# A change to a kernel

A Trainium2 kernel in Tile. Each change is traced through the code before it is run; then its result is given, and at the end why.

## The inputs

From the reference program:

~~~python
D_MODEL = 2048
BATCH = 1
SEQ = 256
DEPTH = 2
N_MIXERS = 2
ATT_GROUPS = ((128, 1), (512, 4), (2048, 16))
N_GROUPS = len(ATT_GROUPS)
HEAD_DIM = 128
HEADS_PER_GROUP = D_MODEL // HEAD_DIM
ATT_WIDTH = HEADS_PER_GROUP * HEAD_DIM
A_IN_COLS = 3 * N_GROUPS * ATT_WIDTH + ATT_WIDTH
BLOCK = 128
N_BUCKETS = 32
MAX_DISTANCE = 2048
CONV_WIDTH = 31
CONV_CH = D_MODEL
B_IN_COLS = 3 * CONV_CH
EPS = 1e-6
N_A = (DEPTH + 1) // 2
N_B = DEPTH // 2
kernel_name = "hybrid_dilated_attn_conformer_conv"
_drawn_inputs = setup_inputs
def setup_inputs(seed: int = 0) -> dict:
    key = jax.random.key(seed)
    ks = jax.random.split(key, 16)
    f32 = jnp.float32
    nrm = lambda k, shape, scale: jax.random.normal(k, shape, f32) * scale
    return {
        "x": nrm(ks[0], (BATCH, SEQ, D_MODEL), 1.0),
        "norm_g": 1.0 + nrm(ks[1], (DEPTH, D_MODEL), 0.02),
        "rel_bias": nrm(ks[2], (N_BUCKETS, N_GROUPS * HEADS_PER_GROUP), 0.3),
        "a_w_in": nrm(ks[3], (N_A, D_MODEL, A_IN_COLS), D_MODEL ** -0.5),
        "a_q_gain": 1.0 + nrm(ks[4], (N_A, N_GROUPS, HEAD_DIM), 0.02),
        "a_k_gain": 1.0 + nrm(ks[5], (N_A, N_GROUPS, HEAD_DIM), 0.02),
        "a_w_out": nrm(ks[6], (N_A, ATT_WIDTH, D_MODEL), ATT_WIDTH ** -0.5),
        "b_w_in": nrm(ks[7], (N_B, D_MODEL, B_IN_COLS), D_MODEL ** -0.5),
        "b_b_in": nrm(ks[8], (N_B, B_IN_COLS), 0.02),
        "b_conv_w": nrm(ks[9], (N_B, CONV_WIDTH, CONV_CH), CONV_WIDTH ** -0.5),
        "b_conv_b": nrm(ks[10], (N_B, CONV_CH), 0.02),
        "b_ln_g": 1.0 + nrm(ks[11], (N_B, CONV_CH), 0.02),
        "b_ln_b": nrm(ks[12], (N_B, CONV_CH), 0.02),
        "b_w_out": nrm(ks[13], (N_B, CONV_CH, D_MODEL), CONV_CH ** -0.5),
        "b_b_out": nrm(ks[14], (N_B, D_MODEL), 0.02),
    }
def setup_inputs(seed=0):
    import zlib
    import numpy as np
    out = dict(_drawn_inputs(seed))
    spreads = {}
    factors = {'norm_g': 4.993,
     'a_q_gain': 8.0,
     'a_k_gain': 8.0,
     'b_b_in': 5.621,
     'b_conv_b': 11.226,
     'b_ln_g': 28.649,
     'b_ln_b': 28.76,
     'b_b_out': 23.864}
    for name, (base, spread) in spreads.items():
        noise = np.random.default_rng([zlib.crc32(name.encode()), seed]).standard_normal(out[name].shape)
        drawn = base * np.exp(spread * noise) if base else spread * noise
        out[name] = __import__('jax').numpy.asarray(drawn.astype(out[name].dtype))
    for name, factor in factors.items():
        out[name] = (out[name] * factor).astype(out[name].dtype)
    return out
~~~

## The kernel

This version passes the check below. Parts that the changes do not touch are left out, as marked.

~~~python
import math
from contextlib import ExitStack
import numpy as np
import concourse.bass as bass
import concourse.tile as tile
from concourse import mybir
from concourse.masks import make_identity
from concourse._compat import with_exitstack
F32 = mybir.dt.float32
F32R = mybir.dt.float32r
AF = mybir.ActivationFunctionType
ALU = mybir.AluOpType
AX = mybir.AxisListType
P = 128
D = 2048
S = 256
KT = D // P
NH = 16
NG = 3
DILATION = (1, 4, 16)
WINDOW = (128, 512, 2048)
NSET = 8
CG = 5
TAPS = 31
EPS = 1e-6
NEG = -1.0e30
N_BUCKETS = 32
MAX_DISTANCE = 2048
V_G0, V_G1, V_QG, V_KG, V_BIN = 0, 16, 32, 35, 38
V_CB, V_LG, V_LB, V_BO, V_CW = 86, 102, 118, 134, 150
V_N = V_CW + KT * TAPS
# ... lines 32 to 38 stand in the diff
    bpool = ctx.enter_context(tc.tile_pool(name="bpool", bufs=1))
    dram = ctx.enter_context(tc.tile_pool(name="dram", bufs=1, space=bass.MemoryType.DRAM))
    psum = ctx.enter_context(tc.tile_pool(name="psum", bufs=1, space=bass.MemoryType.PSUM))
# ... lines 42 to 51 stand in the diff
    N_ALL = N_VI + 2 * KT
    LEAD = 3
# ... lines 54 to 76 stand in the diff
        return nc.vector if n % 3 == 1 else nc.gpsimd
    staged = {}
    def new_chunk(n):
        raw = wpool.tile([P, 1024], F32, tag="raw", name=f"raw{n}")
        hi = wpool.tile([P, 1024], F32R, tag="hi", name=f"hi{n}")
        lo = wpool.tile([P, 1024], F32R, tag="lo", name=f"lo{n}")
        staged[n] = hi, lo
        return raw, hi, lo
    def stage(n):
        raw, hi, lo = new_chunk(n)
        if n < 8:
            xr = load_x(n)
        nc.sync.dma_start(raw, source(n))
        nc.scalar.copy(hi, raw)
        if n < 8:
            split_x(n, xr)
        low_engine(n).tensor_tensor(lo, raw, hi.bitcast(F32), op=ALU.subtract)
    vec = cpool.tile([P, V_N], F32, name="vec")
    ident = cpool.tile([P, P], F32, name="ident")
    ones = cpool.tile([P, 1], F32, name="ones")
    nhalf = cpool.tile([P, 4], F32, name="nhalf")
    nc.gpsimd.memset(ones, 1.0)
    nc.gpsimd.memset(nhalf, -0.5)
    def rsqrt_mean(dst, src, count, n):
        nc.gpsimd.tensor_scalar(dst, src, 1.0 / count, EPS, op0=ALU.mult, op1=ALU.add)
        nc.gpsimd.tensor_tensor(dst, dst, nhalf[:, :n], op=ALU.pow)
    xh = bpool.tile([P, KT, S], F32R, tag="xh", name="xh")
    xl = bpool.tile([P, KT, S], F32R, tag="xl", name="xl")
    mixed = {}
    def open_mixed():
        mixed["h"] = bpool.tile([P, NH, S], F32R, tag="yh", name="yh")
        mixed["l"] = bpool.tile([P, NH, S], F32R, tag="yl", name="yl")
    ph1 = ExitStack()
    apool = ph1.enter_context(tc.tile_pool(name="apool", bufs=1))
# ... lines 111 to 114 left out
    def x_split(k, xr):
        g0 = vec[:, V_G0 + k:V_G0 + k + 1]
        nc.scalar.activation(xh[:, k, :], xr, AF.Copy, scale=g0)
        nc.vector.scalar_tensor_tensor(xl[:, k, :], xr, g0, xh[:, k, :].bitcast(F32), op0=ALU.mult, op1=ALU.subtract)
    def load_first():
        xr = apool.tile([P, 2, S], F32, tag="sc", name="xr0", bufs=2)
        raw, hi, lo = new_chunk(0)
        for i in range(2):
            sl = slice(i * 512, (i + 1) * 512)
            nc.sync.dma_start(raw[:, sl], source(0)[:, sl])
            nc.scalar.dma_start(xr[:, i:i + 1], x_perm[:, i:i + 1, :])
            if i == 0:
                nc.scalar.dma_start(vec[:, :V_HEAD], vecs[:, :V_HEAD])
        warm_up()
        for i in range(2):
            sl = slice(i * 512, (i + 1) * 512)
            nc.scalar.copy(hi[:, sl], raw[:, sl])
            x_split(i, xr[:, i, :])
            nc.vector.tensor_tensor(lo[:, sl], raw[:, sl], hi[:, sl].bitcast(F32), op=ALU.subtract)
    def load_x(c):
        xr = apool.tile([P, 2, S], F32, tag=("sc", "pr")[c % 2], name=f"xr{c}", bufs=2)
# ... lines 136 to 140 left out
    def load_tokens(i):
        if i == 0:
            mixed["x"] = bpool.tile([P, 4, D // 2], F32, tag="yh", name="x_tok")
        nc.sync.dma_start(mixed["x"][:, i, :], x_tok[i])
    def token_squares(i):
        xt = mixed["x"][:, i, :]
        nc.scalar.activation(xt, xt, AF.Square, accum_out=ssx[:, i % 2, i // 2:i // 2 + 1])
    def warm_up():
        ps = t_tile("ps_warm")
        for i in range(20):
            nc.tensor.transpose(ps[:, (i % 4) * P:(i % 4 + 1) * P], ident, ident)
        e = cpool.tile([P, 4], F32, name="e_warm")
        nc.scalar.activation(e, nhalf, AF.Exp)
    def token_sums(ps, c0, src):
        for b in range(2):
            nc.tensor.matmul(ps[:, c0 + b:c0 + b + 1], lhsT=src[:, b * P:(b + 1) * P], rhs=ones, start=True, stop=True)
# ... lines 157 to 159 left out
    def first_norm():
        mixed.clear()
        st = cpool.tile([P, 2], F32, name="st_r0")
        nc.vector.tensor_tensor(st, ssx[:, :, 0], ssx[:, :, 1], op=ALU.add)
        rsqrt_mean(r0, st, D, 2)
        nc.gpsimd.tensor_scalar(r0h, r0, 0.5, 0.0, op0=ALU.mult, op1=ALU.add)
        nc.vector.scalar_tensor_tensor(gqk, vec[:, V_QG:V_QG + NG], P ** -0.5, vec[:, V_KG:V_KG + NG],
                                       op0=ALU.mult, op1=ALU.mult)
        nc.sync.dma_start(vec[:, V_HEAD:], vecs[:, V_HEAD:])
    btab = dram.tile([NH, 4096], F32, name="btab")
    brow = {}
    def bias_load(f):
        if f == 0:
            brow["rb"] = apool.tile([N_BUCKETS, NG * NH], F32, name="rb")
            nc.sync.dma_start(brow["rb"], rel)
            brow["oh"] = apool.tile([N_BUCKETS, 1024], F32, tag="bt", name="oh", bufs=2)
            brow["row"] = apool.tile([NH, 1024], F32, tag="bt", name="row", bufs=2)
            brow["oh_r"] = apool.tile([N_BUCKETS, 1024], F32R, tag="pp", name="oh_r", bufs=1)
        nc.sync.dma_start(brow["oh"], onehot[:, f * 1024:(f + 1) * 1024])
        nc.sync.dma_start(brow["row"], bass.AP(tensor=maskrow.tensor, offset=maskrow.offset + f * 1024,
                                               ap=[[0, NH], [1, 1024]]))
    def bias_split(f):
        if f == 0:
            brow["hi"] = apool.tile([N_BUCKETS, NG * NH], F32R, name="rb_hi")
            brow["lo"] = apool.tile([N_BUCKETS, NG * NH], F32R, name="rb_lo")
            nc.scalar.copy(brow["hi"], brow["rb"])
            nc.vector.tensor_tensor(brow["lo"], brow["rb"], brow["hi"].bitcast(F32), op=ALU.subtract)
        nc.scalar.copy(brow["oh_r"], brow["oh"])
    def bias_rows(f, half):
        ps = t_tile(f"ps_b{f}_{half}")
        for g, c0, c1 in (((0, 0, 512),), ((1, 0, 256), (2, 256, 512)))[half]:
            for i, part in enumerate(("hi", "lo")):
                nc.tensor.matmul(ps[:NH, c0:c1], lhsT=brow[part][:, g * NH:(g + 1) * NH],
                                 rhs=brow["oh_r"][:, half * 512 + c0:half * 512 + c1], start=i == 0, stop=i == 1)
        row = brow["row"][:, half * 512:(half + 1) * 512]
        nc.vector.tensor_tensor(row, ps[:NH, :], row, op=ALU.add)
# ... lines 196 to 204 left out
    def load_bias(head):
        bt = apool.tile([P, 2, 512], F32, tag="bt", name=f"bt{head}", bufs=2)
        base = btab[:, :]
        for f in range(4):
            src = bass.AP(tensor=base.tensor, offset=base.offset + head * 4096 + f * 1024,
# ... lines 210 to 214 left out
    def project(n):
        hi, lo = staged.pop(n)
        cg, kc = divmod(n, 8)
        if kc == 0:
            acc_a[cg] = [acc_tile(f"acc{cg}_{b}") for b in range(2)]
        acc = acc_a[cg]
        order = [(b, p) for b in range(2) for p in range(3)]
        if n < 8:
            order.sort(key=lambda x: x[1])
        for i in range(2):
            k = kc * 2 + i
            wh, wl = hi[:, i * 512:(i + 1) * 512], lo[:, i * 512:(i + 1) * 512]
            for b, p in order:
                sl = slice(b * P, (b + 1) * P)
# ... lines 229 to 237 left out
    def qk_sums(hs, g):
        acc = acc_a[hs * CG + g]
        for b in range(2):
            n = f"{hs}_{g}_{b}"
            sq = apool.tile([P, 4, P], F32, tag="sq", name=f"sq{n}", bufs=2)
# ... lines 243 to 249 left out
    def qk_norm(hs, g):
        acc = acc_a.pop(hs * CG + g)
# ... lines 252 to 256 left out
    def qk_turn(hs, g, b):
        ps = t_tile(f"psq{hs}_{g}_{b}").rearrange("p (c d) -> p c d", c=4)
# ... lines 259 to 262 left out
    def qk_split(hs, g, b):
# ... lines 264 to 266 left out
        ps = sets[hs].pq.pop((g, b))
        sl = slice(b * P, (b + 1) * P)
        qh, ql, kh, kl = qk[:, 0:2, 0, sl], qk[:, 0:2, 1, sl], qk[:, 2:4, 0, sl], qk[:, 2:4, 1, sl]
        nc.scalar.copy(qh, ps[:, 0:2])
        nc.scalar.activation(kh, ps[:, 2:4], AF.Copy, scale=gqk[:, g:g + 1])
        nc.vector.tensor_tensor(ql, ps[:, 0:2], qh.bitcast(F32), op=ALU.subtract)
        nc.vector.scalar_tensor_tensor(kl, ps[:, 2:4], gqk[:, g:g + 1], kh.bitcast(F32), op0=ALU.mult, op1=ALU.subtract)
    def v_split(hs, part, width):
        acc = acc_a[hs * CG + 3 + part]
        out_ = []
        for b in range(2):
            vh = apool.tile([P, width], F32R, tag=f"vh{part}", name=f"vh{hs}_{part}_{b}", bufs=2)
            vl = apool.tile([P, width], F32R, tag=f"vl{part}", name=f"vl{hs}_{part}_{b}", bufs=2)
            nc.scalar.activation(vh, acc[b][:, :width], AF.Copy, scale=r0[:, b:b + 1])
            nc.vector.scalar_tensor_tensor(vl, acc[b][:, :width], r0[:, b:b + 1], vh.bitcast(F32),
                                           op0=ALU.mult, op1=ALU.subtract)
            out_.append((vh, vl))
        if part == 0:
            sets[hs].v01 = out_
        else:
            sets[hs].v2 = out_
    def z_take(hs):
        acc = acc_a.pop(hs * CG + 4)
        sets[hs].zs = []
        for b in range(2):
            zs = apool.tile([P, S], F32, tag="zs", name=f"zs{hs}_{b}", bufs=2)
            nc.scalar.activation(zs, acc[b][:, 256:512], AF.Copy, scale=r0h[:, b:b + 1])
            sets[hs].zs.append(zs)
    def z_gate(hs, b):
        zs = sets[hs].zs[b]
        e = apool.tile([P, S], F32, tag="e", name=f"e{hs}_{b}", bufs=2)
        nc.scalar.activation(e, zs, AF.Tanh)
        nc.vector.scalar_tensor_tensor(zs, e, 1.0, zs, op0=ALU.add, op1=ALU.mult)
    class Unit:
        pass
    def scores(u):
        sl = slice(u.b * P, (u.b + 1) * P)
        u.ps = bank("s", f"s{u.n}", 1)
        u.py = t_tile(f"sy{u.n}").rearrange("p (g c k) -> p g c k", g=2, c=2)
        q, k = u.set.qk[0][:, u.h], u.set.qk[0][:, 2 + u.h]
        for n, (i, j) in enumerate(((0, 0), (0, 1), (1, 0))):
            nc.tensor.matmul(u.ps[:, :S], lhsT=q[:, i, sl], rhs=k[:, j, :], start=n == 0, stop=n == 2)
        for g in range(2):
            q, k = u.set.qk[1 + g][:, u.h], u.set.qk[1 + g][:, 2 + u.h]
            nc.tensor.matmul(u.py[:, g], lhsT=q[:, 0, sl], rhs=k[:, :, sl], start=True, stop=False, skip_group_check=True)
            nc.tensor.matmul(u.py[:, g, 0, :], lhsT=q[:, 1, sl], rhs=k[:, 0, sl], start=False, stop=True,
                             skip_group_check=True)
    def softmax(u):
        sc = apool.tile([P, 512], F32, tag="sc", name=f"sc{u.n}", bufs=2)
        u.m = apool.tile([P, 4], F32, tag="m", name=f"m{u.n}", bufs=4)
        bias = biases[u.head][:, u.b, :].rearrange("p (s i) -> p s i", s=8)[:, :, ::-1]
        s8 = sc.rearrange("p (s i) -> p s i", s=8)
        s4 = sc[:, S:].rearrange("p (g k) -> p g k", g=2)
        nc.vector.tensor_tensor(s8[:, 0:4], u.ps[:, :S].rearrange("p (s i) -> p s i", s=4), bias[:, 0:4], op=ALU.add)
        nc.vector.tensor_tensor(s8[:, 4:8].rearrange("p (g s) i -> p g s i", g=2),
                                u.py[:, :, 0, :].rearrange("p g (s i) -> p g s i", s=2),
                                bias[:, 4:8].rearrange("p (g s) i -> p g s i", g=2), op=ALU.add)
        nc.vector.tensor_tensor(s4, s4, u.py[:, :, 1, :], op=ALU.add)
        nc.vector.tensor_reduce(u.m[:, 1:2], sc, op=ALU.max, axis=AX.X, negate=True)
        u.pr = apool.tile([P, 4, P], F32, tag="pr", name=f"pr{u.n}", bufs=2)
        nc.scalar.activation(u.pr.rearrange("p a b -> p (a b)"), sc, AF.Exp, bias=u.m[:, 1:2], accum_out=u.m[:, 2:3])
    def weigh(u):
        nc.vector.reciprocal(u.m[:, 3:4], u.m[:, 2:3])
        zs = u.set.zs[u.b][:, u.h * P:(u.h + 1) * P]
        nc.vector.tensor_scalar(zs, zs, u.m[:, 3:4], None, op0=ALU.mult)
    def turn(u):
        u.pt = t_tile(f"pt{u.n}").rearrange("p (c q) -> p c q", c=4)
        for c in range(4):
            nc.tensor.transpose(u.pt[:, c, :], u.pr[:, c, :], ident)
    def split(u):
        if u.b == 0:
            u.set.pp[u.h] = apool.tile([P, 4, 4, P], F32R, tag="pp", name=f"pp{u.n}", bufs=1)
        pp = u.set.pp[u.h]
        hi, lo = pp[:, :, 1 + u.b, :], pp[:, :, 3 * u.b, :]
        nc.scalar.copy(hi, u.pt)
        nc.vector.tensor_tensor(lo, u.pt, hi.bitcast(F32), op=ALU.subtract)
    def values(st, h):
        pp, v01, v2 = st.pp.pop(h), st.v01, st.v2
        st.po = bank("o", f"o{st.hs}_{h}", 1)
        po = st.po
        cs = slice(h * P, (h + 1) * P)
        for i in range(2):
            vh, vl = v01[i]
            nc.tensor.matmul(po, lhsT=vh[:, cs], rhs=pp[:, i, :, :], start=i == 0, stop=False, skip_group_check=True)
            nc.tensor.matmul(po[:, P:3 * P], lhsT=vl[:, cs], rhs=pp[:, i, 1:3, :], start=False, stop=False,
                             skip_group_check=True)
        for b in range(2):
            q0 = (1 + b) * P
            for i, ((vh, vl), col) in enumerate(((v01[b], 2 + h), (v2[b], h))):
                cs = slice(col * P, (col + 1) * P)
                nc.tensor.matmul(po[:, 2 * b * P:2 * (b + 1) * P], lhsT=vh[:, cs], rhs=pp[:, 2 + i, 2 * b:2 * b + 2, :],
                                 start=False, stop=False, skip_group_check=True)
                nc.tensor.matmul(po[:, q0:q0 + P], lhsT=vl[:, cs], rhs=pp[:, 2 + i, 1 + b, :],
                                 start=False, stop=i == 1, skip_group_check=True)
    def gated(st, h):
        po = st.po.rearrange("p (c q) -> p c q", c=4)
        xs = apool.tile([P, 2, P], F32, tag="xs", name=f"xs{st.hs}_{h}", bufs=1)
        st.y = apool.tile([P, 2, P], F32, tag="y", name=f"y{st.hs}_{h}", bufs=2)
        nc.scalar.copy(xs, po[:, 0:4:3, :])
        nc.vector.tensor_tensor(st.y, po[:, 1:3, :], xs, op=ALU.add)
        nc.vector.tensor_tensor(st.y, st.y, st.gz.pop(h), op=ALU.mult)
    def y_split(st, h):
        head = 2 * st.hs + h
        src = st.y.rearrange("p b (f i) -> p (b f) i", f=2)
        if not mixed:
            open_mixed()
        hi = mixed["h"][:, head, :].rearrange("p (i f) -> p f i", f=4)
        lo = mixed["l"][:, head, :].rearrange("p (i f) -> p f i", f=4)
        nc.scalar.copy(hi, src)
        nc.vector.tensor_tensor(lo, src, hi.bitcast(F32), op=ALU.subtract)
    def z_turn(st, h):
        st.pz[h] = t_tile(f"pz{st.hs}_{h}")
        for b in range(2):
            nc.tensor.transpose(st.pz[h][:, b * P:(b + 1) * P], st.zs[b][:, h * P:(h + 1) * P], ident)
    def z_put(st, h):
        st.gz[h] = apool.tile([P, 2, P], F32, tag="gz", name=f"gz{st.hs}_{h}", bufs=2)
        nc.scalar.copy(st.gz[h].rearrange("p b q -> p (b q)"), st.pz.pop(h)[:, :2 * P])
    for hs in range(NSET):
        n0 = hs * CG * 8
        last = hs == NSET - 1
        for h in range(2):
            at(n0 + 34 + 2 * h, load_bias, 2 * hs + h)
        for g in range(NG):
            e = n0 + g * 8 + 7
            if e == 7:
                at(e + 4, first_norm)
                e += 4
            at(e + 1, qk_sums, hs, g)
            at(e + 3, qk_norm, hs, g)
            late = 2 * (hs > 0 and g == 0)
            at(e + late + 4, qk_turn, hs, g, 0)
            at(e + late + 5, qk_split, hs, g, 0)
            at(e + 3 * late // 2 + 5, qk_turn, hs, g, 1)
            at(e + 3 * late // 2 + 6, qk_split, hs, g, 1)
        at(n0 + 32, v_split, hs, 0, 512)
        e = n0 + 39
        at(e + 1 - last, v_split, hs, 1, 256)
        at(e + 1 - last, z_take, hs)
        at(e + 2 + last, z_gate, hs, 0)
        at(e + 3 + 2 * last, z_gate, hs, 1)
        for i in range(4):
            u = Unit()
            u.set, u.h, u.b, u.head, u.n = sets[hs], i // 2, i % 2, 2 * hs + i // 2, f"{hs}_{i}"
            t = e + 1 + 2 * i if last else e + 3 + 3 * i
            for dt, fn in ((0, scores), (1, softmax), (2, weigh), (3, turn), (4, split)):
                at(t + dt, fn, u)
            if u.b == 1:
                at(t + 5, values, sets[hs], u.h)
                if last and u.h == 0:
                    t += 2
                at(t + 4, z_turn, sets[hs], u.h)
                at(t + 5, z_put, sets[hs], u.h)
# ... lines 419 to 548 stand in the diff
        before = [i for i, x in enumerate(line) if x[0] == ("merge", j - 2)]
        first = (("first", j), 0.0, conv_first, (j, u, cw, c))
        if before:
            line.insert(before[0] + 1, first)
        else:
            conv_first(j, u, cw, c)
        for t in range(2, TAPS):
# ... lines 556 to 563 stand in the diff
        nc.vector.scalar_tensor_tensor(c[t % 2], u[:, t:t + S], vec[:, cw + t:cw + t + 1], c[t % 2],
                                       op0=ALU.mult, op1=ALU.add)
    def conv_merge(j, c):
        half = f.pool.tile([P, S], F32, tag="half", name=f"half{j}", bufs=2)
        if j <= HALF_J:
            nc.scalar.copy(half, c[1])
        else:
# ... lines 571 to 619 stand in the diff
        nc.vector.tensor_tensor(vv, st[:, :2], st[:, :2], op=ALU.mult)
        nc.vector.tensor_tensor(vv, st[:, 2:4], vv, op=ALU.subtract)
        f.rn = f.pool.tile([P, 4], F32, name="rn")
        rsqrt_mean(f.rn[:, :2], vv, 1, 2)
# ... lines 624 to 642 stand in the diff
    def norm_silu(q):
        for i in range(2):
            j = 2 * q + i
            nc.scalar.activation(f.nq[q][:, i, :], f.nq[q][:, i, :], AF.Silu, scale=vec[:, V_LG + j:V_LG + j + 1],
                                 bias=vec[:, V_LB + j:V_LB + j + 1])
    def norm_gate(q):
        js = slice(2 * q, 2 * q + 2)
        nc.vector.tensor_tensor(f.nq[q], f.nq[q], f.gate[:, js, :], op=ALU.mult)
    def norm_high(q):
        js = slice(2 * q, 2 * q + 2)
        nc.scalar.copy(f.bh[:, js, :], f.nq[q])
# ... lines 654 to 697 stand in the diff
        stage(n)
    for n in range(N_ALL):
        f.n = n
        if n + LEAD < N_ALL:
            stage(n + LEAD)
        if n < N_A:
            project(n)
        elif n < N_WO:
            project_out(n, N_A, mixed["h"], mixed["l"], "wo")
        elif n < N_VI:
            project_b(n)
        else:
            project_out(n, N_VI, f.bh, f.bl, "vo")
# ... lines 711 to 717 stand in the diff
    ratio = np.log(d / np.float32(half)).astype(np.float32) / np.float32(math.log(MAX_DISTANCE / half))
    large = half + (ratio * np.float32(N_BUCKETS - half)).astype(np.int32)
    return np.where(dist < half, dist, np.minimum(large, N_BUCKETS - 1))
def _bias_constants():
    onehot = np.zeros((N_BUCKETS, 4, 8, 128), np.float32)
    mask = np.full((4, 8, 128), NEG, np.float32)
    for f in range(4):
        for s in range(8):
            g = 0 if s < 4 else 1 if s < 6 else 2
            fk = s if s < 4 else 2 * (f // 2) + s % 2
            dil, win = DILATION[g], WINDOW[g]
            for j in range(127):
                dist = 4 * (j - 63) + f - fk
                if dist >= 0 and dist % dil == 0 and dist <= win:
# ... lines 732 to 743 stand in the diff
    from concourse.bass_utils import run_bass_kernel_spmd as _run
    a = {k: np.asarray(v) for k, v in inputs.items()}
    x = a["x"][0]
# ... lines 747 to 753 stand in the diff
        cols(a["norm_g"][0]), cols(a["norm_g"][1]), a["a_q_gain"][0].T, a["a_k_gain"][0].T,
        cols(a["b_b_in"][0]), cols(a["b_conv_b"][0]), cols(a["b_ln_g"][0]), cols(a["b_ln_b"][0]),
        cols(a["b_b_out"][0]),
        a["b_conv_w"][0].reshape(TAPS, KT, P).transpose(2, 1, 0).reshape(P, KT * TAPS)], axis=1)
    arrays["rel"] = a["rel_bias"]
    arrays["onehot"], arrays["maskrow"] = _bias_constants()
    w = a["a_w_in"][0].reshape(D, 10, NSET, 2 * P)
    order = [0, 1, 3, 4, 6, 7, 2, 5, 8, 9]
    w = np.stack([w[:, o] for o in order], axis=2)
# ... lines 763 to 778 stand in the diff
~~~

## The check

Each version is built for the chip and then run in the instruction-level simulator with its race detector on. The run must end, and the outputs must be finite and agree with the reference within bounds. A version can fail by a data race, a semaphore race, a deadlock, NaN or inf, wrong values, a read of memory that it has not written, or a refusal by the build. The simulator fills memory that was never written with NaN and refuses most reads of bytes that still belong to an earlier tile. Tile gives a tile its slot at its first write; tiles of one tag take their slots in the order in which the code first writes them, while other ready work may be reordered; a deadlock over slots is found when the kernel is built.

## Change 1, to the kernel above

~~~diff
--- before.py
+++ after.py
@@ -32,7 +32,7 @@
 V_HEAD = V_BIN
 @with_exitstack
 def hybrid_kernel(ctx: ExitStack, tc: tile.TileContext, x_perm, x_tok, x_nat, vecs, rel, onehot, maskrow,
-                  w_in, w_out, v_in, v_out, out):
+                  w_in, w_out, v_in, v_out, b_out, out):
     nc = tc.nc
     cpool = ctx.enter_context(tc.tile_pool(name="cpool", bufs=1))
     wpool = ctx.enter_context(tc.tile_pool(name="wpool", bufs=5))
@@ -42,10 +42,16 @@
     ctx.enter_context(tc.manual_schedule())
     def bank(tag, name, bufs):
         return psum.tile([P, 512], F32, tag=tag, name=name, bufs=bufs)
+    turns = {"acc": 0, "t": 0}
+    ring = [0, 1, 2, 3]
     def acc_tile(name):
-        return bank("acc", name, 4)
-    def t_tile(name):
-        return bank("t", name, 2)
+        turns["acc"] += 1
+        return bank(f"acc{ring[turns['acc'] % len(ring)]}", name, 1)
+    def t_tile(name, i=None):
+        if i is None:
+            turns["t"] += 1
+            i = turns["t"] % 2
+        return bank(f"t{i}", name, 1)
     N_A = NSET * CG * 8
     N_WO = N_A + 2 * KT
     N_VI = N_WO + 6 * KT
@@ -54,23 +60,18 @@
     steps = {}
     def at(n, fn, *args):
         steps.setdefault(n, []).append((fn, args))
-    units, z_next = [], 0
-    for j in range(KT):
-        units += [2 * j, 2 * j + 1]
-        if j % 2 and j > 2:
-            units.append(32 + z_next)
-            z_next += 1
-    units += [32 + j for j in range(z_next, KT)]
+    NGLU = 8
+    NB = 12
     def source(n):
         if n < N_A:
             return w_in[n]
         if n < N_WO:
             return w_out[n - N_A]
         if n < N_VI:
-            return v_in[2 * units[(n - N_WO) // 2] + (n - N_WO) % 2]
+            return v_in[n - N_WO]
         return v_out[n - N_VI]
     def low_engine(n):
-        if n < N_WO + 8:
+        if n < N_WO + 12:
             return nc.gpsimd if N_A + 3 <= n < N_A + 16 else nc.vector
         if n < N_VI - 3:
             return nc.gpsimd
@@ -419,130 +420,155 @@
                 at(t + 6 - (last and u.h == 0), gated, sets[hs], u.h)
                 at(t + 7 - (last and u.h == 0), y_split, sets[hs], u.h)
     oacc = {}
+    def three(acc, xh_, xl_, wh, wl, first, last):
+        nc.tensor.matmul(acc, lhsT=xh_, rhs=wh, start=first, stop=False)
+        nc.tensor.matmul(acc, lhsT=xl_, rhs=wh, start=False, stop=False)
+        nc.tensor.matmul(acc, lhsT=xh_, rhs=wl, start=False, stop=last)
+    def pair(accs, hi, lo, kc, mh, ml, blocks_first):
+        order = [(i, b) for i in range(2) for b in range(2)]
+        if blocks_first:
+            order.sort(key=lambda x: x[1])
+        for i, b in order:
+            k, cs, ts = 2 * kc + i, slice(i * 512, (i + 1) * 512), slice(b * P, (b + 1) * P)
+            three(accs[b], mh[:, k, ts], ml[:, k, ts], hi[:, cs], lo[:, cs], k == 0, k == KT - 1)
     def project_out(n, n0, mh, ml, tag):
         hi, lo = staged.pop(n)
         m = n - n0
         if m < KT:
             if m == 0:
-                oacc["w"] = [acc_tile(f"{tag}w{i}") for i in range(4)]
-            for ct in range(8):
-                acc = oacc["w"][ct // 2][:, (ct % 2) * S:(ct % 2 + 1) * S]
-                wh, wl = hi[:, ct * P:(ct + 1) * P], lo[:, ct * P:(ct + 1) * P]
-                nc.tensor.matmul(acc, lhsT=wh, rhs=mh[:, m, :], start=m == 0 and ct % 2 == 0, stop=False,
-                                 skip_group_check=True)
-                nc.tensor.matmul(acc, lhsT=wh, rhs=ml[:, m, :], start=False, stop=False, skip_group_check=True)
-                nc.tensor.matmul(acc, lhsT=wl, rhs=mh[:, m, :], start=False, stop=m == KT - 1, skip_group_check=True)
-                oacc[ct] = acc
-        else:
-            ct, half = 8 + (m - KT) // 2, m % 2
-            if half == 0:
-                oacc[ct] = acc_tile(f"{tag}{ct}")[:, :S]
-            products(oacc[ct], hi, lo, half, mh, ml)
-    def products(acc, hi, lo, half, mh, ml):
-        for i in range(8):
-            k = half * 8 + i
-            wh, wl = hi[:, i * P:(i + 1) * P], lo[:, i * P:(i + 1) * P]
-            nc.tensor.matmul(acc, lhsT=wh, rhs=mh[:, k, :], start=k == 0, stop=False)
-            nc.tensor.matmul(acc, lhsT=wh, rhs=ml[:, k, :], start=False, stop=False)
-            nc.tensor.matmul(acc, lhsT=wl, rhs=mh[:, k, :], start=False, stop=k == KT - 1)
+                for cg in range(2):
+                    oacc[cg] = [acc_tile(f"{tag}{cg}_{b}") for b in range(2)]
+            for cg in range(2):
+                cs = slice(cg * 512, (cg + 1) * 512)
+                for b in range(2):
+                    ts = slice(b * P, (b + 1) * P)
+                    three(oacc[cg][b], mh[:, m, ts], ml[:, m, ts], hi[:, cs], lo[:, cs], m == 0, m == KT - 1)
+            return
+        cg, kc = divmod(m, 8)
+        if kc == 0:
+            oacc[cg] = [acc_tile(f"{tag}{cg}_{b}") for b in range(2)]
+        pair(oacc[cg], hi, lo, kc, mh, ml, kc == 7)
     f = Set()
     def load_residual():
-        f.x1 = bpool.tile([P, KT, S], F32, tag="xh", name="x1")
+        f.x1 = bpool.tile([P, 2, D], F32, tag="xh", name="x1")
         for q in range(4):
-            at(N_A + 1 + 2 * q, nc.sync.dma_start, f.x1[:, q * 4:(q + 1) * 4, :], x_nat[:, q * 4:(q + 1) * 4, :])
+            sl = slice(q * 512, (q + 1) * 512)
+            at(N_A + 1 + 2 * q, nc.sync.dma_start, f.x1[:, :, sl], x_nat[:, :, sl])
     def open_second():
         ph1.close()
         f.pool = ctx.enter_context(tc.tile_pool(name="fpool", bufs=1))
         f.hh = f.pool.tile([P, KT, S], F32R, name="hh")
         f.hl = f.pool.tile([P, KT, S], F32R, name="hl")
-        f.gate = f.pool.tile([P, KT, S], F32, name="gate")
+        f.bo = f.pool.tile([P, 2 * D], F32, tag="gate", name="bo")
         f.d = bpool.tile([P, KT, S], F32, tag="xl", name="d")
-        f.ss1 = f.pool.tile([P, S], F32, name="ss1")
-        f.r1 = f.pool.tile([P, S], F32, name="r1")
+        f.ss1 = f.pool.tile([P, 2, 4], F32, name="ss1")
         f.mu = f.pool.tile([P, S], F32, name="mu")
-        f.usum = f.pool.tile([P, S], F32, name="usum")
-        f.dsum = f.pool.tile([P, S], F32, name="dsum")
-        f.qsum = f.pool.tile([P, S], F32, name="qsum")
-    def residual(ct):
-        nc.vector.tensor_tensor(f.x1[:, ct, :], oacc.pop(ct), f.x1[:, ct, :], op=ALU.add)
-    def square_sum(ct):
-        if ct == 0:
-            nc.scalar.activation(f.ss1, f.x1[:, ct, :], AF.Square)
-            return
-        sq = f.pool.tile([P, S], F32, tag="sq1", name=f"sq1_{ct}", bufs=2)
-        nc.scalar.activation(sq, f.x1[:, ct, :], AF.Square)
-        (nc.vector if ct == KT - 1 else nc.gpsimd).tensor_tensor(f.ss1, f.ss1, sq, op=ALU.add)
-    def h_split(ct):
-        g1 = vec[:, V_G1 + ct:V_G1 + ct + 1]
-        nc.scalar.activation(f.hh[:, ct, :], f.x1[:, ct, :], AF.Copy, scale=g1)
-        nc.vector.scalar_tensor_tensor(f.hl[:, ct, :], f.x1[:, ct, :], g1, f.hh[:, ct, :].bitcast(F32),
-                                       op0=ALU.mult, op1=ALU.subtract)
+        f.sb = f.pool.tile([P, 512], F32, name="sb")
+    def residual(cg):
+        for b in range(2):
+            xs = f.x1[:, b, cg * 512:(cg + 1) * 512]
+            nc.vector.tensor_tensor(xs, oacc[cg][b], xs, op=ALU.add)
+        oacc.pop(cg)
+    def square_sum(cg):
+        for b in range(2):
+            sq = f.pool.tile([P, 512], F32, tag="ev", name=f"sq1_{cg}_{b}", bufs=4)
+            nc.scalar.activation(sq, f.x1[:, b, cg * 512:(cg + 1) * 512], AF.Square, accum_out=f.ss1[:, b, cg:cg + 1])
+    def x_turn(q):
+        f.pt[q] = t_tile(f"px{q}").rearrange("p (c t) -> p c t", c=2)
+        for c in range(2):
+            for b in range(2):
+                ct = 2 * q + c
+                nc.tensor.transpose(f.pt[q][:, c, b * P:(b + 1) * P], f.x1[:, b, ct * P:(ct + 1) * P], ident)
+    def h_split(q):
+        ps = f.pt.pop(q)
+        for c in range(2):
+            ct = 2 * q + c
+            g1 = vec[:, V_G1 + ct:V_G1 + ct + 1]
+            nc.scalar.activation(f.hh[:, ct, :], ps[:, c], AF.Copy, scale=g1)
+            nc.vector.scalar_tensor_tensor(f.hl[:, ct, :], ps[:, c], g1, f.hh[:, ct, :].bitcast(F32),
+                                           op0=ALU.mult, op1=ALU.subtract)
+    f.pt = {}
     at(N_A, load_residual)
     at(N_A + 14, open_second)
-    for ct in range(KT):
-        if ct < 8:
-            at(N_A + KT - 1, residual, ct)
-            at(N_A + KT + ct // 2, h_split, ct)
-            at(N_A + KT + ct // 2, square_sum, ct)
-        else:
-            e = N_A + KT + 2 * (ct - 8) + 1
-            at(e, residual, ct)
-            at(e, h_split, ct)
-            at(e, square_sum, ct)
+    for cg, e in enumerate((N_A + 15, N_A + 15, N_A + 23, N_A + 31)):
+        at(e, residual, cg)
+        e += 2 * (cg == 1)
+        at(e + 1, square_sum, cg)
+        for i in range(2):
+            at(e + 1 + i, x_turn, 2 * cg + i)
+            at(e + 2 + i, h_split, 2 * cg + i)
     def spread(ps, c0, col):
         for b in range(2):
             nc.tensor.matmul(ps[:, c0 + b * P:c0 + (b + 1) * P], lhsT=col[:, b:b + 1].to_broadcast([P, P]), rhs=ident,
                              start=True, stop=True)
     def r1_sums():
-        f.ps = acc_tile("ps_r1")
-        token_sums(f.ps, 0, f.ss1)
         st = f.pool.tile([P, 2], F32, name="st_r1")
-        nc.vector.tensor_copy(st, f.ps[:, :2])
-        f.rc = f.pool.tile([P, 2], F32, name="rc_r1")
-        rsqrt_mean(f.rc, st, D, 2)
-    def r1_spread():
-        spread(f.ps, S, f.rc)
-        nc.scalar.copy(f.r1, f.ps[:, S:2 * S])
-    at(N_WO, r1_sums)
-    at(N_WO + 1, r1_spread)
-    acc_b = {}
+        nc.vector.tensor_reduce(st, f.ss1, op=ALU.add, axis=AX.X)
+        f.r1 = f.pool.tile([P, 2], F32, name="r1")
+        rsqrt_mean(f.r1, st, D, 2)
+    def bias_fetch():
+        nc.sync.dma_start(f.bo[:, :D], bass.AP(tensor=b_out.tensor, offset=b_out.offset, ap=[[0, P], [1, D]]))
+    def bias_add(b):
+        nc.vector.tensor_tensor(f.x1[:, b, :], f.x1[:, b, :], f.bo[:, :D], op=ALU.add)
+        if b == 1:
+            f.gate = f.pool.tile([P, KT, S], F32, tag="gate", name="gate")
+    at(N_WO + 1, r1_sums)
+    at(N_WO - 4, bias_fetch)
+    at(N_WO + 4, bias_add, 0)
+    at(N_WO + 6, bias_add, 1)
+    acc_b, ev_b, ps_g = {}, {}, {}
     def project_b(n):
         hi, lo = staged.pop(n)
-        i, half = divmod(n - N_WO, 2)
-        if half == 0:
-            acc_b[units[i]] = acc_tile(f"b{units[i]}")[:, :S]
-        products(acc_b[units[i]], hi, lo, half, f.hh, f.hl)
+        g, kc = divmod(n - N_WO, 8)
+        if kc == 0:
+            if g == 0:
+                ring[:] = [i for i in ring if i != 3]
+                open_convolution()
+            acc_b[g] = [acc_tile(f"b{g}_{b}") for b in range(2)]
+        pair(acc_b[g], hi, lo, kc, f.hh, f.hl, kc in (0, 7))
+    def open_convolution():
+        f.sums = bank("acc3", "sums", 1)
+        f.u = []
+        for i in range(2):
+            u = bpool.tile([P, 8, TAPS - 1 + S], F32, tag=("yh", "yl")[i], name=f"u{i}")
+            nc.gpsimd.memset(u[:, :, :TAPS - 1], 0.0)
+            f.u += [u[:, j, :] for j in range(8)]
+    def take_group(g):
+        accs = acc_b.pop(g)
+        ev_b[g] = []
+        for b in range(2):
+            ev = f.pool.tile([P, 512], F32, tag="ev", name=f"ev{g}_{b}", bufs=4)
+            nc.scalar.activation(ev, accs[b], AF.Copy, scale=f.r1[:, b:b + 1])
+            ev_b[g].append(ev)
+    def turn_group(g, part, t):
+        ps = ps_g[g, part] = t_tile(f"pg{g}_{part}", t).rearrange("p (c t) -> p c t", c=2)
+        for c in range(2):
+            for b in range(2):
+                ct = 2 * part + c
+                nc.tensor.transpose(ps[:, c, b * P:(b + 1) * P], ev_b[g][b][:, ct * P:(ct + 1) * P], ident)
     line = []
     HALF_J = 6
+    CHUNK = 2.72
     clock = [0.0]
     def busy(us):
         clock[0] += us
     def run_line(now):
         clock[0] = max(clock[0], now)
-        while line and clock[0] < now + 2.64:
+        while line and clock[0] < now + CHUNK:
             cost, fn, args = line.pop(0)[1:]
             fn(*args)
             busy(cost)
-    def glu_gate(j):
-        f.tg = f.pool.tile([P, S], F32, tag="tg", name=f"tg{j}", bufs=2)
-        nc.vector.tensor_tensor(f.tg, acc_b.pop(2 * j + 1), f.r1, op=ALU.mult)
-        bg = V_BIN + 16 + j
-        nc.scalar.activation(f.tg, f.tg, AF.Sigmoid, bias=vec[:, bg:bg + 1])
-        busy(0.34)
-    def glu_value(j):
-        f.ta = acc_b.pop(2 * j)
-        nc.vector.tensor_tensor(f.ta, f.ta, f.r1, op=ALU.mult)
-        busy(0.34)
-    def glu(j):
-        u = f.pool.tile([P, TAPS - 1 + S], F32, tag="u", name=f"u{j}", bufs=3)
-        nc.gpsimd.memset(u[:, :TAPS - 1], 0.0)
-        nc.vector.scalar_tensor_tensor(u[:, TAPS - 1:], f.ta, vec[:, V_BIN + j:V_BIN + j + 1], f.tg,
-                                       op0=ALU.add, op1=ALU.mult)
-        busy(0.4)
-        if j == 0:
-            conv_line(j, u)
-        else:
-            at(f.n + 1, conv_line, j, u)
+    def glu(g):
+        pa, pg = ps_g.pop((g, 0)), ps_g.pop((g, 1))
+        ev_b.pop(g)
+        for c in range(2):
+            j = 2 * g + c
+            tg = f.pool.tile([P, S], F32, tag="tg", name=f"tg{j}", bufs=2)
+            nc.scalar.activation(tg, pg[:, c], AF.Sigmoid, bias=vec[:, V_BIN + 16 + j:V_BIN + 17 + j])
+            nc.vector.scalar_tensor_tensor(f.u[j][:, TAPS - 1:], pa[:, c], vec[:, V_BIN + j:V_BIN + j + 1], tg,
+                                           op0=ALU.add, op1=ALU.mult)
+            busy(0.4)
+            at(f.n + 1, conv_line, j, f.u[j])
     def conv_line(j, u):
         c = []
         cw = V_CW + j * TAPS
@@ -556,8 +582,8 @@
             line.append((("tap", j), 0.4, conv_tap, (u, cw, c, t)))
         line.append((("merge", j), 0.7, conv_merge, (j, c)))
     def conv_first(j, u, cw, c):
-        tags = (("s", "o"), ("t", "t"))[j % 2]
-        c += [bank(tags[i], f"c{j}_{i}", 2 if tags[i] == "t" else 1)[:, :S] for i in range(2)]
+        ps = bank(("s", "o")[j % 2], f"c{j}", 1)
+        c += [ps[:, :S], ps[:, S:]]
         nc.scalar.activation(c[0], u[:, 0:S], AF.Identity, scale=vec[:, cw:cw + 1], bias=vec[:, V_CB + j:V_CB + j + 1])
         nc.scalar.activation(c[1], u[:, 1:1 + S], AF.Copy, scale=vec[:, cw + 1:cw + 2])
     def conv_tap(u, cw, c, t):
@@ -571,49 +597,53 @@
             nc.vector.tensor_tensor(half, c[1], f.mu, op=ALU.subtract)
         nc.vector.tensor_tensor(f.d[:, j, :], c[0], half, op=ALU.add)
         if j == 0:
-            nc.gpsimd.tensor_copy(f.usum, f.d[:, 0, :])
+            nc.scalar.copy(f.sums[:, S:], f.d[:, 0, :])
         elif j < HALF_J:
-            nc.gpsimd.tensor_tensor(f.usum, f.usum, f.d[:, j, :], op=ALU.add)
+            nc.vector.tensor_tensor(f.sums[:, S:], f.sums[:, S:], f.d[:, j, :], op=ALU.add)
+            busy(0.36)
             if j == HALF_J - 1:
-                at(f.n + 2, mid_sums)
-                at(f.n + 4, mid_spread)
+                nc.scalar.copy(f.sb[:, :S], f.sums[:, S:])
+                at(f.n + 1, mid_sums)
+                at(f.n + 2, mid_spread)
         elif j == HALF_J:
             nc.vector.tensor_tensor(f.d[:, :j + 1, :], f.d[:, :j + 1, :], f.mu[:, None, :].to_broadcast([P, j + 1, S]),
                                     op=ALU.subtract)
             busy(2.2)
-            at(f.n + 1, gather, 0)
-            at(f.n + 2, gather, j)
-            for i in range(1, j):
-                at(f.n + 2 + 4 * i, gather, i)
+            for i in (0, j, *range(1, j)):
+                squares(i)
         else:
-            gather(j)
-            if j == KT - 1:
-                at(f.n + 1, ln_sums)
+            squares(j)
     def mid_sums():
-        f.ps = acc_tile("ps_mid")
-        token_sums(f.ps, 0, f.usum)
+        token_sums(f.sums, 0, f.sb[:, :S])
         f.mc = f.pool.tile([P, 2], F32, name="mc")
-        nc.vector.tensor_scalar(f.mc, f.ps[:, :2], 1.0 / (HALF_J * P), None, op0=ALU.mult)
+        nc.vector.tensor_scalar(f.mc, f.sums[:, :2], 1.0 / (HALF_J * P), None, op0=ALU.mult)
     def mid_spread():
-        spread(f.ps, S, f.mc)
-        nc.scalar.copy(f.mu, f.ps[:, S:2 * S])
-    def gather(j):
+        spread(f.sums, 0, f.mc)
+        nc.scalar.copy(f.mu, f.sums[:, :S])
+    def squares(j):
         d = f.d[:, j, :]
-        eng = nc.vector if j == KT - 1 else nc.gpsimd
         if j == 0:
-            nc.scalar.activation(f.qsum, d, AF.Square)
+            nc.scalar.activation(f.sums[:, :S], d, AF.Square)
             return
         sq = f.pool.tile([P, S], F32, tag="sq1", name=f"lsq{j}", bufs=2)
         nc.scalar.activation(sq, d, AF.Square)
-        eng.tensor_tensor(f.qsum, f.qsum, sq, op=ALU.add)
         if j == HALF_J:
-            nc.gpsimd.tensor_copy(f.dsum, d)
-        elif j > HALF_J:
-            eng.tensor_tensor(f.dsum, f.dsum, d, op=ALU.add)
+            nc.scalar.copy(f.sums[:, S:], d)
+        before = [i for i, x in enumerate(line) if x[0][0] == "sum"]
+        place = before[-1] + 2 if before else 3
+        line.insert(min(place, len(line)), (("sum", j), 0.75 if j > HALF_J else 0.4, gather, (j, sq)))
+    def gather(j, sq):
+        out_ = f.sb if j == KT - 1 else f.sums
+        if j > HALF_J:
+            nc.vector.tensor_tensor(out_[:, S:], f.sums[:, S:], f.d[:, j, :], op=ALU.add)
+        nc.vector.tensor_tensor(out_[:, :S], f.sums[:, :S], sq, op=ALU.add)
+        if j == KT - 1:
+            ring[:] = [0, 1, 2, 3]
+            at(f.n + 1, ln_sums)
     def ln_sums():
-        f.ps = acc_tile("ps_ln")
-        token_sums(f.ps, 0, f.dsum)
-        token_sums(f.ps, 2, f.qsum)
+        f.ps = t_tile("ps_ln", 0)
+        token_sums(f.ps, 0, f.sb[:, S:])
+        token_sums(f.ps, 2, f.sb[:, :S])
         st = f.pool.tile([P, 4], F32, name="st_ln")
         nc.vector.tensor_scalar(st, f.ps[:, :4], 1.0 / D, None, op0=ALU.mult)
         vv = f.pool.tile([P, 2], F32, name="vv")
@@ -624,19 +654,19 @@
         nc.vector.scalar_tensor_tensor(f.rn[:, 2:4], st[:, :2], -1.0, f.rn[:, :2], op0=ALU.mult, op1=ALU.mult)
         at(f.n + 1, ln_spread)
     def ln_spread():
-        f.rnb = t_tile("ps_rn").rearrange("p (a b) -> p a b", a=2)
+        f.rnb = t_tile("ps_rn", 0).rearrange("p (a b) -> p a b", a=2)
         spread(f.rnb[:, 0, :], 0, f.rn[:, 0:2])
         spread(f.rnb[:, 1, :], 0, f.rn[:, 2:4])
         f.bh = bpool.tile([P, KT, S], F32R, tag="yh", name="bh")
         f.bl = bpool.tile([P, KT, S], F32R, tag="yl", name="bl")
         f.nq = {}
         for q in range(KT // 2):
-            t = max(f.n + 1 + q, N_VI + 2 * q - 8)
-            for dt, fn in enumerate((norm, norm_silu, norm_gate, norm_high, norm_low)):
+            t = max(f.n + 1 + 3 * q // 2, N_VI + 2 * q - 6)
+            for dt, fn in ((0, norm), (0, norm_silu), (1, norm_gate), (1, norm_high), (2, norm_low)):
                 at(t + dt, fn, q)
     def norm(q):
         js = slice(2 * q, 2 * q + 2)
-        uq = f.nq[q] = bank(("s", "o", "t")[q % 3], f"nq{q}", 1 if q % 3 < 2 else 2).rearrange("p (a b) -> p a b", a=2)
+        uq = f.nq[q] = bank(("s", "o")[q % 2], f"nq{q}", 1).rearrange("p (a b) -> p a b", a=2)
         for i in range(2):
             nc.vector.tensor_tensor((f.d[:, js, :], uq)[i], f.d[:, js, :], f.rnb[:, i:i + 1, :].to_broadcast([P, 2, S]),
                                     op=(ALU.mult, ALU.add)[i])
@@ -654,44 +684,33 @@
     def norm_low(q):
         js = slice(2 * q, 2 * q + 2)
         nc.vector.tensor_tensor(f.bl[:, js, :], f.nq.pop(q), f.bh[:, js, :].bitcast(F32), op=ALU.subtract)
-    def z_scale(j):
-        nc.vector.tensor_tensor(f.gate[:, j, :], acc_b.pop(32 + j), f.r1, op=ALU.mult)
-        busy(0.34)
-    def z_silu(j):
-        nc.scalar.activation(f.gate[:, j, :], f.gate[:, j, :], AF.Silu, bias=vec[:, V_BIN + 32 + j:V_BIN + 33 + j])
-    def add_bias(j):
-        nc.scalar.activation(f.x1[:, j, :], f.x1[:, j, :], AF.Identity, bias=vec[:, V_BO + j:V_BO + j + 1])
-    glu_end = 0
-    for i, un in enumerate(units):
-        e = N_WO + 2 * i + 1
-        if un >= 32:
-            at(e + (i < len(units) - 1), z_scale, un - 32)
-        elif un % 2 == 0:
-            at(e + 1, glu_value, un // 2)
+    def z_silu(g, part):
+        ps = ps_g.pop((g, part))
+        for c in range(2):
+            j = 4 * (g - NGLU) + 2 * part + c
+            nc.scalar.activation(f.gate[:, j, :], ps[:, c], AF.Silu, bias=vec[:, V_BIN + 32 + j:V_BIN + 33 + j])
+    for g in range(NB):
+        e = N_WO + 8 * g + 7
+        at(e, take_group, g)
+        if g < NGLU:
+            at(e + 1, turn_group, g, 1, 1)
+            at(e + 1, turn_group, g, 0, 0)
+            at(e + 2, glu, g)
         else:
-            late = 0 if un == 1 else 1
-            at(e + late, glu_gate, un // 2)
-            at(e + late + 1, glu, un // 2)
-            glu_end = e + late + 1
-    for i, un in enumerate(units):
-        e = N_WO + 2 * i + 1
-        if un >= 32:
-            j = un - 32
-            at(max(e + 2, glu_end + 2 + j // 2), z_silu, j)
-    for j in range(KT):
-        at(N_WO + 12 + 3 * j, add_bias, j)
-    def store(ct):
-        o = f.pool.tile([P, S], F32, tag="ob", name=f"ob{ct}", bufs=8)
-        nc.vector.tensor_tensor(o, oacc.pop(ct), f.x1[:, ct, :], op=ALU.add)
-        if ct == KT - 1:
-            nc.sync.dma_start(out[ct], o)
-        else:
-            at(f.n + 1, nc.sync.dma_start, out[ct], o)
-    for ct in range(KT):
-        if ct < 8:
-            at(N_VI + KT - 1, store, ct)
-        else:
-            at(N_VI + KT + 2 * (ct - 8) + 1, store, ct)
+            for part in range(2):
+                at(e + 1 + 2 * part, turn_group, g, part, 1)
+                at(e + 2 + 2 * part, z_silu, g, part)
+    def store(cg):
+        accs = oacc.pop(cg)
+        for b in range(2):
+            o = f.pool.tile([P, 512], F32, tag="ev", name=f"ob{cg}_{b}", bufs=4)
+            for h in range(1 + (cg == 3 and b == 1)):
+                sl = slice(h * S, (h + 1) * S) if cg == 3 and b == 1 else slice(0, 512)
+                c0 = cg * 512
+                nc.vector.tensor_tensor(o[:, sl], accs[b][:, sl], f.x1[:, b, c0 + sl.start:c0 + sl.stop], op=ALU.add)
+                (nc.sync, nc.scalar)[h].dma_start(out[b * P:(b + 1) * P, c0 + sl.start:c0 + sl.stop], o[:, sl])
+    for cg, m in enumerate((15, 15, 23, 31)):
+        at(N_VI + m, store, cg)
     make_identity(nc, ident)
     load_first()
     for n in range(1, LEAD):
@@ -711,7 +730,7 @@
         for fn, args in steps.pop(n, ()):
             fn(*args)
         if N_WO <= n:
-            run_line(2.64 * (n - N_WO))
+            run_line(CHUNK * (n - N_WO))
 def _bucket(dist):
     half = N_BUCKETS // 2
     d = np.maximum(dist, 1).astype(np.float32)
@@ -732,12 +751,11 @@
                     mask[f, s, j] = 0.0
                     onehot[int(_bucket(np.array(dist))), f, s, j] = 1.0
     return onehot.reshape(N_BUCKETS, 4096), mask.reshape(1, 4096)
-def _tiles(w):
-    c = w.shape[1] // P
-    return w.reshape(2, 8, P, c, P).transpose(3, 0, 2, 1, 4).reshape(c, 2, P, 1024)
+def _groups(w):
+    c = w.shape[1]
+    return w.reshape(8, 2, P, c, 512).transpose(3, 0, 2, 1, 4).reshape(c * 8, P, 1024)
 def _out_chunks(w):
-    rows = w[:, :1024].reshape(KT, P, 1024)
-    return np.concatenate([rows, _tiles(w[:, 1024:]).reshape(KT, P, 1024)])
+    return np.concatenate([w[:, :1024].reshape(KT, P, 1024), _groups(w[:, 1024:].reshape(D, 2, 512))])
 def kernel(**inputs):
     import concourse.bacc as _bacc
     import concourse.tile as _tile
@@ -747,7 +765,7 @@
     arrays = {}
     arrays["x_perm"] = x.reshape(64, 4, KT, P).transpose(3, 2, 1, 0).reshape(P, KT, S)
     arrays["x_tok"] = x.reshape(64, 4, D).transpose(1, 0, 2).reshape(2, P, 2, D // 2).transpose(2, 0, 1, 3).reshape(4, P, D // 2)
-    arrays["x_nat"] = x.reshape(S, KT, P).transpose(2, 1, 0)
+    arrays["x_nat"] = x.reshape(2, P, D).transpose(1, 0, 2)
     def cols(v):
         return v.reshape(-1, P).T
     arrays["vecs"] = np.concatenate([
@@ -763,16 +781,17 @@
     w = w.reshape(8, 2, P, NSET, CG, 512).transpose(3, 4, 0, 2, 1, 5)
     arrays["w_in"] = w.reshape(NSET * CG * 8, P, 1024)
     arrays["w_out"] = _out_chunks(a["a_w_out"][0])
-    vi = a["b_w_in"][0].reshape(D, 3, KT, P)
-    ag = vi[:, :2].transpose(0, 2, 1, 3).reshape(D, 2 * D)
-    arrays["v_in"] = _tiles(np.concatenate([ag, vi[:, 2].reshape(D, D)], axis=1)).reshape(96, P, 1024)
+    vi = a["b_w_in"][0].reshape(D, 3, 8, 2 * P)
+    ag = vi[:, :2].transpose(0, 2, 1, 3).reshape(D, 8, 512)
+    arrays["v_in"] = _groups(np.concatenate([ag, vi[:, 2].reshape(D, 4, 512)], axis=1))
     arrays["v_out"] = _out_chunks(a["b_w_out"][0])
+    arrays["b_out"] = a["b_b_out"]
     arrays = {k: np.ascontiguousarray(v) for k, v in arrays.items()}
     nc = _bacc.Bacc("TRN2", target_bir_lowering=False, num_devices=1)
     args = [nc.dram_tensor(k, v.shape, mybir.dt.from_np(v.dtype), kind="ExternalInput").ap() for k, v in arrays.items()]
-    args.append(nc.dram_tensor("out_t", (KT, P, S), F32, kind="ExternalOutput").ap())
+    args.append(nc.dram_tensor("out_t", (S, D), F32, kind="ExternalOutput").ap())
     with _tile.TileContext(nc) as tc:
         hybrid_kernel(tc, *args)
     r = _run(nc, [arrays], core_ids=[0])
     got = np.asarray(r.results[0]["out_t"])
-    return np.ascontiguousarray(got.reshape(D, S).T)[None]
+    return got[None]
~~~

### Trace

1. Hunks in order.
- Signature: adds `b_out`.
- PSUM: tag `acc` (4 bufs) becomes `acc0..3`, tag `t` (2 bufs) becomes `t0`,`t1`, with a turn counter and a mutable `ring`.
- `source`/`low_engine`: `v_in` in plain order, vector low parts to N_WO+12.
- Output projections: tokens on partitions, 512 columns per bank; `x1` is [P,2,D].
- `open_second`: `bo` shares tag `gate`; `ev`, `sb` are new; `usum`, `dsum`, `qsum` go.
- `x_turn`/`h_split`, `r1` per token, `bias_add`, 12 groups in `project_b`, `f.u` in tags `yh`/`yl`, `f.sums` in `acc3`.
- Convolution: both partials in one bank `s` or `o`; statistics in `f.sums`; `gather` enters `line`.
- `ln_*`, `norm`, `z_silu`, `store`, host packing.

2. Banks: `acc0..3`, `t0`, `t1`, `s`, `o` make eight, the limit. Phase A takes 80 acc tiles (turns 1–80). The first output projection takes turns 81–84 on banks 1,2,3,0, then 85,86 on 1,2 and 87,88 on 3,0. At N_WO the ring is [0,1,2]: turn 89 is bank 2 and 90 is bank 0. Bank 2 last held turn 86, read by `residual(2)` at N_A+23; banks 0 and 3 held turns 88 and 87, read by `residual(3)` at N_A+31. All are emitted before `project_b(N_WO)`, so `sums` in `acc3` is free. Group 1 takes banks 1,2; bank 2 is freed by `take_group(0)` at N_WO+7. Group 11 takes turns 111,112.

3. Does fixed alternation of `t0`/`t1` block where two floating slots did not? Normal set, offsets from n0: sy0 42, pt0 45, sy1 45, pt1 48, sy2 48, pz 49, pt2 51, sy3 51, psq0 53, pt3 54, pz 55, psq1 55. Each needs the reader of the tile two before: softmax0 at 43, split0 at 46, softmax1 at 46, split1 at 49 (appended before `z_turn`), softmax2 49, z_put 50, split2 52, softmax3 52, qk_split 54, split3 55. All precede. Last set: pz0 at e+9 follows sy3, whose softmax is at e+8; pt3 at e+10 follows split2; pz1 at e+11 follows z_put at e+10. The inside of `qk_sums`/`qk_norm` is left out, so any `t_tile` there is undecided.

4. Turning `x1`: px0 at N_A+16, px1 at +17 after h_split0, px2 at +18, px3 at +19, px6 at N_WO, px7 at N_WO+1. h_split(6) fills k=12,13 at N_WO+1 and h_split(7) fills k=14,15 at N_WO+2; `project_b` needs them at N_WO+6 and +7. `ss1` is complete with square_sum(3) at N_WO, and `r1_sums` is at N_WO+1, before `take_group(0)` at +7. `bias_add` changes `x1` at +4 and +6, after every turn and square is emitted.

5. Packing. `_groups` gives chunk (c,kc), partition p, columns i*512, matching `k = 2 * kc + i`. Value and gate are 256 columns each, so parts 0 and 1 are value and gate of j=2g+c. z: j=4(g-8)+2part+c. Correct. `bo` is [P,2D] but only `[:D]` is written and read. The argument order ends `v_out`, `b_out`, as in the signature. `x_nat` is [P,2,D]. Each `u` half is 8*286*4 = 9152 bytes in a 16384-byte slot.

6. Operands: the PSUM page of the Trainium skill allows one PSUM tensor input per VectorE instruction. `gather`: sums (PSUM) with d or sq (SBUF). `glu`: pa with `tg`. `h_split`: ps with `hh`. Merge: c[0] with `half`. `residual` and `store`: acc with `x1`. GpSimd, barred from PSUM by the same page, gets only SBUF in `rsqrt_mean`.

7. Are `f.sums` halves clobbered? Merges 0–5 accumulate in `[S:]`, then ACT copies to `sb`. `mid_sums` and `mid_spread` then write `[:S]` with start=True, which the same page says clears bits, not data. Merge 6 is about 4.5 chunks after merge 5, beyond f.n+2, so `mu` exists. squares(0) then overwrites `[:S]` and squares(6) `[S:]`.

8. `sq1` has 2 bufs, yet merge 6 emits six squares (lsq6,1,2,3,4,5) before any gather. Can ACT stalling on lsq2 lock with DVE? lsq2 needs gather6, lsq5 needs gather3. Start of `line` is chunk 10, clock 27.2. Merge 6 starts at 27.2+73.8+1.8+11.6+3.2 = 117.6, chunk 43. Afterwards the line is first8, tap, tap, sum6, tap, sum1, tap, sum2, tap, sum3, so gather3 is emitted at 117.6+2.9+3.2 = 123.7, chunk 45. DVE work before it: taps of j=7, whose `conv_first` came after merge 5, before the stalled ACT entries. A DVE instruction awaiting later ACT output would close a cycle, such as `glu`. But glu(4) was at chunk 41, glu(5) is at 49, and `take_group(5)` is at 47. `stage` puts low parts on GpSimd there. gather6 can run, lsq2 follows, and the chain unwinds.

9. Does the line finish before N_VI (chunk 96)? Costs: taps 185.6, merges 11.2, adds 1.8, subtract 2.2, sums 9.15, glu of groups 1–7 5.6; total 215.55, end 242.75. gather(15) starts at 242.0, chunk 88 (limit 242.08), or 89 at worst. ring is restored there, so the N_VI turns 113–116 take banks 1,2,3,0, all distinct. Bank 1 is freed by `take_group(11)` at chunk 95, bank 3 by gather(15). ln_sums is at 89, ln_spread at 90.

10. norm times are then max(91+3q//2, 90+2q): 91,92,94,96,98,... to 104. norm(2) reuses `s` at 94, after norm_low(0) at 93; norm(3) at 96 follows low(1) at 94. One chunk later gives 92,93,95,96 with lows at 94,95: still clear. norm_low(0) at 93 or 94 precedes project_out at 96; norm_low(7) at 106 precedes 110.

11. `gate` 12–15 come from group 11 at N_VI+1 and +3; norm_gate(6) is N_VI+7. z turns use only `t1`, while `rnb` holds `t0`, last used by glu(7) at chunk 65. `bh` and `bl` follow all taps on `u`. `store` pops groups 0,1 at N_VI+15, before banks 1,2 are retaken at +16. The split last tile writes both halves before their DMAs.

12. Weighing. No fault was met first on any printed path. The riskiest access is the six `sq1` writes ahead of their gathers; `place = before[-1] + 2 if before else 3` places those gathers before the next `glu`. The unseen `qk_sums` body and the close clock remain risks. The forecast is a pass.

Verdict before the run: it passes the check (chance of passing: 80 in 100).

### Result

The version passed the check. It also gave the right result on a Trainium2 chip.

## Why change 1 passed

A near version read memory that it had not written, or went out of bounds:

~~~text
RuntimeError: Attempt to read data for sbuf tensor mu_8868 (id: 1543) accessed memory that's potentially conflicting with
  - qk7_1_7989 (line 266, id: 1391)
  - qk7_2_8174 (line 266, id: 1424)
~~~

From that version to this one:

~~~diff
--- before.py
+++ after.py
@@ -604,9 +604,6 @@
             if j == HALF_J - 1:
                 nc.scalar.copy(f.sb[:, :S], f.sums[:, S:])
-                n = f.n + 2
-                while (n - N_WO) % 8 not in (3, 4):
-                    n += 1
-                at(n, mid_sums)
-                at(n + 2, mid_spread)
+                at(f.n + 1, mid_sums)
+                at(f.n + 2, mid_spread)
         elif j == HALF_J:
             nc.vector.tensor_tensor(f.d[:, :j + 1, :], f.d[:, :j + 1, :], f.mu[:, None, :].to_broadcast([P, j + 1, S]),
@@ -618,11 +615,10 @@
             squares(j)
     def mid_sums():
-        f.ps = t_tile("ps_mid", 0)
-        token_sums(f.ps, 0, f.sb[:, :S])
+        token_sums(f.sums, 0, f.sb[:, :S])
         f.mc = f.pool.tile([P, 2], F32, name="mc")
-        nc.vector.tensor_scalar(f.mc, f.ps[:, :2], 1.0 / (HALF_J * P), None, op0=ALU.mult)
+        nc.vector.tensor_scalar(f.mc, f.sums[:, :2], 1.0 / (HALF_J * P), None, op0=ALU.mult)
     def mid_spread():
-        spread(f.ps, S, f.mc)
-        nc.scalar.copy(f.mu, f.ps[:, S:2 * S])
+        spread(f.sums, 0, f.mc)
+        nc.scalar.copy(f.mu, f.sums[:, :S])
     def squares(j):
         d = f.d[:, j, :]
~~~

The place where the near version failed is `mu`: `mid_spread` must write it before merge 6 (j = HALF_J) subtracts it from `f.d`. Merge 5 starts at 27.2+73.1+1.44+2.4 = 104.14, chunk 38. Merge 6 starts at 117.6, chunk 43. Here `at(f.n + 1, mid_sums)` and `at(f.n + 2, mid_spread)` give chunks 39 and 40, so `nc.scalar.copy(f.mu, f.sums[:, :S])` is emitted three chunks ahead.

The near version began at chunk 40 and advanced until `(n - N_WO) % 8` was 3 or 4: `mid_sums` at 43, `mid_spread` at 45. Merge 6 at 43 then read `f.mu` with no write emitted before it. The message names `mu_8868` over bytes of `qk7_1_7989` and `qk7_2_8174`. It does not name the reading instruction, which is likely that subtraction.

That wait likely served to place `ps_mid` in a gap in the use of `t0`. Using `f.sums` removes the need: the running sum lies in `[S:]` and has been copied to `sb`, while the means use `[:S]`, free until `squares(0)`.

The rule comes from the code and the message: steps are emitted in chunk order, and a read emitted before its write gets no dependency on it. The version also gave the right result on the chip; the near version on a chip is not run.

The trace in hindsight. Step 7 decided it: "Merge 6 is about 4.5 chunks after merge 5, beyond f.n+2, so `mu` exists". Recounted, the gap is 4.56 chunks from the end of merge 5, with `mid_sums` at 39, the write of `mu` at 40 and its first read at 43. The final step ranked the `sq1` gathers as riskier; the near version failed at `mu`.

Step 11 is false in "`rnb` holds `t0`, last used by glu(7) at chunk 65": `ps_ln` takes `t0` in `ln_sums` at chunk 89 and is read there, so its conclusion still stands.

The pass settles the doubts left open for this build: the unseen `qk_sums` body, on which step 3 rested, and the close clock at chunk 88 in step 9.

To carry over. When work is emitted by a cost clock, compute the chunk in which a value is written and the chunk of its first read. A step delayed to find a free PSUM bank can slip behind its reader.
